# A change to a kernel

A Trainium2 kernel in Tile. Each change is traced through the code before it is run; then its result is given, and at the end why.

## The inputs

From the reference program:

~~~python
D_MODEL = 1024
BATCH = 1
SEQ = 256
DEPTH = 2
N_MIXERS = 2
N_HEADS = 16
HEAD_DIM = D_MODEL // N_HEADS
MOBA_BLOCK = 256
MOBA_TOPK = 3
Q_CHUNK = 32
ROPE_THETA = 10000.0
CONV_WIDTH = 3
D_FF = 2816
RMS_EPS = 1e-6
NEG_INF = -1e30
N_CONV_LAYERS = (DEPTH + 1) // 2
N_ATTN_LAYERS = DEPTH // 2
POOL_WINDOWS = (2, 4, 8, 16)
POOL_GROUP = D_MODEL // 8
POOL_WIDTH = POOL_GROUP * len(POOL_WINDOWS)
SSM_D_INNER = D_MODEL
SSM_HEAD_DIM = 64
SSM_HEADS = SSM_D_INNER // SSM_HEAD_DIM
SSM_GROUPS = 2
SSM_STATE = 128
SSM_CONV = 4
SSM_CHUNK = 128
SSM_CONV_DIM = SSM_D_INNER + 2 * SSM_GROUPS * SSM_STATE
EVEN_IN = POOL_WIDTH + SSM_D_INNER + SSM_CONV_DIM + SSM_HEADS
EVEN_MIX = POOL_WIDTH + SSM_D_INNER
FOX_HEADS = 8
FOX_HEAD_DIM = 64
FOX_WIDTH = FOX_HEADS * FOX_HEAD_DIM
MLA_HEADS = 8
MLA_NOPE = 64
MLA_ROPE = 32
MLA_V = 64
MLA_Q_RANK = 512
MLA_KV_RANK = 256
ODD_IN = 3 * FOX_WIDTH + FOX_HEADS + MLA_Q_RANK + MLA_KV_RANK + MLA_ROPE
ATTN_BLOCK = 128
LN_EPS = 1e-5
def setup_inputs(seed=0):
    out = dict(first_inputs(seed))
    for name, value in second_inputs(seed + 1).items():
        if name != "x":
            out[name + "_2"] = value
    return out
def setup_inputs(seed=0):
    import zlib
    import numpy as np
    out = dict(_drawn_inputs(seed))
    spreads = {}
    factors = {'ffn_norm': 3.149,
     'pool_scale_2': 3.271,
     'conv_b_2': 8.0,
     'q_norm_w_2': 8.0,
     'kv_norm_w_2': 8.0,
     'fgate_b_2': 36.136}
    for name, (base, spread) in spreads.items():
        noise = np.random.default_rng([zlib.crc32(name.encode()), seed]).standard_normal(out[name].shape)
        drawn = base * np.exp(spread * noise) if base else spread * noise
        out[name] = __import__('jax').numpy.asarray(drawn.astype(out[name].dtype))
    for name, factor in factors.items():
        out[name] = (out[name] * factor).astype(out[name].dtype)
    return out
~~~

## The kernel

This version passes the check below. Parts that the changes do not touch are left out, as marked.

~~~python
import math
from contextlib import ExitStack
import numpy as np
import concourse.bass as bass
import concourse.tile as tile
from concourse import mybir
from concourse._compat import with_exitstack
F32 = mybir.dt.float32
F32R = mybir.dt.float32r
AF = mybir.ActivationFunctionType
ALU = mybir.AluOpType
AX = mybir.AxisListType
PSUM = bass.MemoryType.PSUM
P = 128
T = 256
D = 1024
KD = 8
FF = 2816
MF = 22
RMS_EPS = 1e-6
LN_EPS = 1e-5
ALPHA = 4.0 ** 0.25
NEG = -1e30
CHUNK = 2048
PIECE = 1024
NB = 9
LOOK = 8
def _plan():
    pieces = []
    def col(name, ks, c0, w=P):
        pieces.append([(name, k, ((c0, c0 + w),)) for k in ks])
    def ffn_conv(l):
        for m in range(MF):
            col(f"up{l}", range(KD), m * P)
            col(f"up{l}", range(KD), FF + m * P)
    def ffn_glu(l):
        for m in range(MF):
            col(f"gate{l}", range(KD), m * P)
            col(f"lift{l}", range(KD), m * P)
    def down(name):
        for m in range(KD):
            for ks in (range(0, 8), range(8, 16), range(16, 22)):
                col(name, ks, m * P)
    def tok(name, c0, w, kt):
        for k in range(0, kt, 2):
            for half in range(w // 512):
                pieces.append([(name, k + i, ((c0 + half * 512, c0 + half * 512 + 512),)) for i in range(2)])
    for j in range(KD):
        for base in (D, 2 * D, 0):
            col("sc_in", range(KD), base + j * P)
    for m in range(KD):
        col("sc_out", range(KD), m * P)
    ffn_conv(0)
    down("down0")
    tok("qkv", 2 * D, 512, KD)
    for j in range(KD):
        col("qkv", range(KD), j * P)
        col("qkv", range(KD), D + j * P)
        if 2 <= j < 6:
            pieces.append([("qkv", 2 * j - 4 + i, ((2 * D + 512, 3 * D),)) for i in range(2)])
    for m in range(KD):
        col("wo", range(KD), m * P)
    ffn_conv(1)
    down("down1")
    for name in EVEN_ORDER:
        if name[0] == "u":
            pieces.append([("even_in", 2 * int(name[1]) + i, ((0, 512),)) for i in range(2)])
        else:
            col("even_in", range(KD), EVEN_COL[name], 16 if name == "dt" else P)
    pieces.append([("pool", g, ((0, P),)) for g in range(4)])
    for m in range(0, KD, 2):
        pieces.append([("even_out", k, ((i * P, i * P + P),)) for i in (m, m + 1) for k in range(4)])
    for m in range(KD):
        col("even_out", range(4, 12), m * P)
    ffn_glu(0)
    down("down2")
    for c0 in ODD_TILES[:6]:
        col("odd_in", range(KD), c0)
    tok("odd_in", 1024, 512, KD)
    pieces.append([("odd_in", k, ((2312, 2344),) * 3 + ((1536, 1544),)) for k in range(KD)])
    for m in range(0, 4, 2):
        pieces.append([("uq", k, tuple((h * 96, h * 96 + 64) for h in (2 * i, 2 * i + 1)))
                       for i in (m, m + 1) for k in range(4)])
    pieces.append([("uq", k, tuple((h * 96 + 64, h * 96 + 96) for h in range(4 * i, 4 * i + 4)))
                   for i in range(2) for k in range(4)])
    pieces.append([("ukv", k, tuple((h * P, h * P + 64) for h in (2 * i, 2 * i + 1)))
                   for i in range(4) for k in range(2)])
    pieces.append([("ukv", k, tuple((h * P + 64, h * P + P) for h in range(8))) for k in range(2)])
    for c0 in ODD_TILES[6:]:
        col("odd_in", range(KD), c0)
    for m in range(KD):
        col("odd_out", ODD_ORDER, m * P)
    ffn_glu(1)
    down("down3")
    return pieces
EVEN_COL = {}
for _j in range(8):
    EVEN_COL[f"z{_j}"] = 512 + _j * P
for _j in range(12):
    EVEN_COL[f"c{_j}"] = 1536 + _j * P
EVEN_COL["dt"] = 3072
EVEN_ORDER = "z0 z1 z2 c8 c9 c10 dt c11 c0 z3 c1 u0 c2 z4 u1 c3 z5 u2 c4 z6 u3 c5 z7 c6 c7".split()
SEG_AT = (14, 14, 15, 15, 20, 20, 21, 21)
MUL_AT = (16, 17, 18, 19, 22, 24, 26, 27)
SILU_AT = {}
ODD_CQ = [1544 + j * P for j in range(4)]
ODD_CKV = [2056 + j * P for j in range(2)]
ODD_TILES = ODD_CQ + ODD_CKV
ODD_ORDER = (4, 5, 6, 7, 0, 1, 2, 3)
for _j in range(4):
    ODD_TILES = ODD_TILES + [_j * P, 512 + _j * P]
def _width(unit):
    return sum(b - a for a, b in unit[2])
PLAN = _plan()
WIDTHS = [sum(_width(u) for u in piece) for piece in PLAN]
def _chunks():
    out, cur, tot = [], [], 0
    for i, w in enumerate(WIDTHS):
        cap = PIECE if len(out) < 4 else CHUNK
        if cur and tot + w > cap:
            out.append((cur, tot))
            cur, tot = [], 0
        cur.append(i)
        tot += w
    out.append((cur, tot))
    return out
CHUNKS = _chunks()
PARS = [("mix0", 8), ("sc_w0", 8), ("sc_w1", 8), ("sc_w2", 8), ("ffn0", 8), ("mix1", 8), ("ffn1", 8), ("final", 8)]
# ... lines 129 to 138 left out
NPAR = _o
WIN = 2 * P + 16
CSTS = [("ident", P), ("tri", P), ("ones", P), ("cos", T), ("sin", T), ("cos2", T), ("sin2", T), ("rot", P),
# ... lines 142 to 146 left out
NCST = _o
KEEP = COFF["mask"]
LATE = COFF["win"]
@with_exitstack
def _core(ctx: ExitStack, tc: tile.TileContext, ws, xT, par_d, cst_d, out_d, stop=99):
    nc = tc.nc
    PE, ACT, DVE = nc.tensor, nc.scalar, nc.vector
    const = ctx.enter_context(tc.tile_pool(name="const", bufs=1))
    wpool = ctx.enter_context(tc.tile_pool(name="wpool", bufs=1))
    acts = ctx.enter_context(tc.tile_pool(name="acts", bufs=1))
    tmp = ctx.enter_context(tc.tile_pool(name="tmp", bufs=2))
    pp = ctx.enter_context(tc.tile_pool(name="pp", bufs=1, space=PSUM))
    class Stream:
        def __init__(self):
            self.off = self.nload = self.nprep = self.nget = 0
            self.raw, self.made, self.where, self.half = {}, [], {}, []
            for ci, (ids, tot) in enumerate(CHUNKS):
                o = 0
                for i in ids:
                    self.where[i] = (ci, o)
                    o += WIDTHS[i]
        def load(self):
            if self.nload >= len(CHUNKS):
                return
            ids, tot = CHUNKS[self.nload]
            t = wpool.tile([P, CHUNK], F32, name="raw", bufs=3)
            nc.sync.dma_start(t[:, :tot], ws[self.off:self.off + P * tot].rearrange("(p c) -> p c", p=P))
            self.off += P * tot
            self.raw[self.nload] = t
            self.nload += 1
        def prep(self):
            i = self.nprep
            ci, o = self.where[i]
            w = WIDTHS[i]
            raw = self.raw[ci][:, o:o + w]
            hi = wpool.tile([P, PIECE], F32R, name="whi", bufs=NB)
            lo = wpool.tile([P, PIECE], F32R, name="wlo", bufs=NB)
            ACT.activation(hi[:, :w], raw, AF.Copy)
            self.made.append((hi, lo))
            self.half.append((i, ci, raw, hi[:, :w], lo[:, :w]))
            self.nprep += 1
        def low(self):
            for i, ci, raw, hi, lo in self.half:
                DVE.tensor_tensor(lo, raw, hi.bitcast(F32), op=ALU.subtract)
                if i == CHUNKS[ci][0][-1]:
                    del self.raw[ci]
                    self.load()
            self.half = []
        def high(self, most=1, ahead=LOOK):
            while most > 0 and self.nprep < min(self.nget + ahead, len(PLAN)):
                self.prep()
                most -= 1
        def fill(self, most=1, ahead=LOOK):
            self.high(most, ahead)
            self.low()
        def get(self, *names):
            i = self.nget
            assert PLAN[i][0][0] in names, (i, PLAN[i][0], names)
            self.fill(1, 1)
            hi, lo = self.made[i]
            self.made[i] = None
            self.nget += 1
            units, o = [], 0
            for u in PLAN[i]:
                w = _width(u)
                units.append((hi[:, o:o + w], lo[:, o:o + w]))
                o += w
            return units
    W = Stream()
    par = const.tile([P, NPAR], F32, name="par")
    cst = const.tile([P, KEEP], F32, name="cst")
    def pc(name, j=0, n=1):
        return par[:, POFF[name] + j:POFF[name] + j + n]
    def cc(name, a=0, b=None):
        w = dict(CSTS)[name]
        return cst[:, COFF[name] + a:COFF[name] + (w if b is None else b)]
    x = [acts.tile([P, T], F32, name=f"x{k}") for k in range(KD)]
    nc.sync.dma_start(par[:, 0:64], par_d[:, 0:64])
    for k in range(KD):
        nc.sync.dma_start(x[k], xT[:, k, :])
        if k == 1:
            W.load()
        if k == 5:
            W.load()
    W.load()
    nc.sync.dma_start(cst, cst_d[:, :KEEP])
    nc.gpsimd.dma_start(par[:, 64:NPAR], par_d[:, 64:NPAR])
    eps_r = const.tile([P, 1], F32, name="eps_r")
    eps_l = const.tile([P, 1], F32, name="eps_l")
    one1 = const.tile([P, 1], F32, name="one1")
    dummy = const.tile([P, 1], F32, name="dummy")
    DVE.memset(eps_r, RMS_EPS)
    DVE.memset(eps_l, LN_EPS)
    DVE.memset(one1, 1.0)
    identr = const.tile([P, P], F32R, name="identr")
    maskr = const.tile([P, 3 * P], F32R, name="maskr")
    maskTr = const.tile([P, 3 * P], F32R, name="maskTr")
    sel16r = const.tile([P, 16], F32R, name="sel16r")
    sel8r = const.tile([P, 8], F32R, name="sel8r")
    def consts_late():
        t = wpool.tile([P, CHUNK], F32, name="raw", bufs=3)
        nc.sync.dma_start(t[:, :LATE - KEEP], cst_d[:, KEEP:LATE])
        ACT.activation(identr, cc("ident"), AF.Copy)
        for n, d in (("mask", maskr), ("maskT", maskTr), ("sel16", sel16r), ("sel8", sel8r)):
            ACT.activation(d, t[:, COFF[n] - KEEP:COFF[n] - KEEP + dict(CSTS)[n]], AF.Copy)
    def bank():
        return pp.tile([P, 512], F32, name="ps", bufs=8)
    def t256(name="cv", bufs=4):
        return tmp.tile([P, T], F32, name=name, bufs=bufs)
    def mm3(out, wunit, op, start, stop):
        wh, wl = wunit
        xh, xl = op
        PE.matmul(out, lhsT=wh, rhs=xh, start=start, stop=False)
        PE.matmul(out, lhsT=wh, rhs=xl, start=False, stop=False)
        PE.matmul(out, lhsT=wl, rhs=xh, start=False, stop=stop)
    def tt(out, a, b, op=ALU.mult):
        DVE.tensor_tensor(out, a, b, op=op)
    def stt(out, a, s, b, op0, op1):
        DVE.scalar_tensor_tensor(out, a, s, b, op0=op0, op1=op1)
    def split(src, hi, lo, scale=None):
        if scale is None:
            ACT.activation(hi, src, AF.Copy)
            tt(lo, src, hi.bitcast(F32), ALU.subtract)
        else:
            ACT.activation(hi, src, AF.Copy, scale=scale)
            stt(lo, src, scale, hi.bitcast(F32), ALU.mult, ALU.subtract)
    def table(f, after):
        ACT.activation(dummy, after[:, 0:1], f, scale=0.0)
    def bcast(cols, n, name):
        dg = tmp.tile([P, 4, P], F32, name="diag", bufs=1)[:, :n, :]
        tt(dg, cc("ident").unsqueeze(1).to_broadcast([P, n, P]), cols.unsqueeze(2).to_broadcast([P, n, P]))
        ps = bank()
        def go():
            PE.matmul(ps[:, :n * P], lhsT=cc("ones"), rhs=dg.rearrange("p a b -> p (a b)"), start=True, stop=True)
            outs = []
            for i in range(n // 2):
                o = t256(f"bc_{name}{i}", 1)
                if i:
                    DVE.tensor_copy(o, ps[:, i * T:(i + 1) * T])
                else:
                    ACT.activation(o, ps[:, i * T:(i + 1) * T], AF.Copy)
                outs.append(o)
            return outs
        return go
    def colsum(ps, i, terms):
        for t in range(2):
            for n, a in enumerate(terms):
                PE.matmul(ps[:, 2 * i + t:2 * i + t + 1], lhsT=a[:, t * P:(t + 1) * P], rhs=one1,
                          start=n == 0, stop=n == len(terms) - 1)
    def small(name, n=2):
        return tmp.tile([P, n], F32, name=name, bufs=1)
    def rstd(out, var, eps):
        n = var.shape[1]
        sd, t = small("sd", n), small("sdt", n)
        ACT.activation(sd, var, AF.Sqrt, bias=eps)
        DVE.tensor_scalar(var, var, scalar1=eps, scalar2=-0.5, op0=ALU.add, op1=ALU.mult)
        DVE.reciprocal(out, sd)
        tt(t, out, out)
        tt(t, t, var)
        stt(out, t, 1.5, out, ALU.add, ALU.mult)
    def pairs(pool, name, n, w=T):
        return [(pool.tile([P, w], F32R, name=f"{name}h{k}"), pool.tile([P, w], F32R, name=f"{name}l{k}")) for k in range(n)]
    class Rms:
        lift_at = 4
        cols = T
        def __init__(self, g, keep=False):
            self.g, self.keep, self.sq = g, keep, {}
            self.full = pairs(acts, "xg", KD, T + 2)
            self.xg = [(h[:, :T], l[:, :T]) for h, l in self.full]
            self.op = self.xg
        def high(self, k):
            ACT.activation(self.xg[k][0], x[k], AF.Copy, scale=pc(self.g, k))
            self.sq[k] = t256("sq", 3)
            ACT.activation(self.sq[k], x[k], AF.Square)
        def mid(self, k):
            pass
        def low(self, k):
            stt(self.xg[k][1], x[k], pc(self.g, k), self.xg[k][0].bitcast(F32), ALU.mult, ALU.subtract)
            sq = self.sq.pop(k)
            if k == 0:
                self.acc = t256("sacc", 1)
                self.first = sq
            elif k == 1:
                tt(self.acc, self.first, sq, ALU.add)
            elif k < KD - 1:
                tt(self.acc, self.acc, sq, ALU.add)
            else:
                self.last = sq
        def stats(self):
            ps = bank()
            colsum(ps, 0, [self.acc, self.last])
            self.rcol, var = small("rcol"), small("lvar")
            DVE.tensor_scalar(var, ps[:, 0:2], scalar1=1.0 / D, scalar2=None, op0=ALU.mult)
            rstd(self.rcol, var, eps_r)
            self.go = bcast(self.rcol, 2, "r")
        def spread(self):
            self.rb, = self.go()
        def norm(self, k):
            y = x[k] if self.keep else t256()
            stt(y, x[k], pc(self.g, k), self.rb, ALU.mult, ALU.mult)
            split(y, *self.op[k])
        def lift(self, ps, out):
            tt(out, ps[:, :T], self.rb)
    class Ln:
        lift_at = 8
        cols = T + 2
        def __init__(self, g, last=False):
            self.g, self.last_one, self.sq = g, last, {}
            self.first = self.accz = self.accq = None
            if not last:
                self.full = pairs(acts, "xg", KD, T + 2)
                self.op = [(h[:, :T], l[:, :T]) for h, l in self.full]
                for k in range(KD):
                    h, l = (a[:, T:] for a in self.full[k])
                    gb = par[:, POFF[g] + 2 * k:POFF[g] + 2 * k + 2]
                    ACT.activation(h, gb, AF.Copy)
                    tt(l, gb, h.bitcast(F32), ALU.subtract)
        def add(self, k, ps, scaled=False):
            self.scaled = scaled
            if k < 3:
# ... lines 367 to 370 left out
                if k == 2:
                    cps = bank()
                    colsum(cps, 0, [x[0], x[1]])
                    col = small("ccol")
                    ACT.activation(col, cps[:, 0:2], AF.Copy, scale=1.0 / T)
                    self.go = bcast(col, 2, "c")
                return
            if k == 3:
                self.cb, = self.go()
                self.shift(k)
            tt(x[k], x[k], ps, ALU.add)
            self.high(k)
            if k + 1 < KD:
                self.shift(k + 1)
        def shift(self, k):
            if self.scaled:
                tt(x[k], x[k], self.cb, ALU.subtract)
            else:
                stt(x[k], x[k], ALPHA, self.cb, ALU.mult, ALU.subtract)
        def mid(self, k):
            if 3 <= k < 6:
                tt(x[k - 3], x[k - 3], self.cb, ALU.subtract)
                self.high(k - 3)
        def low(self, k):
            if k >= 3:
                self.use(k)
            if 3 <= k < 6:
                self.use(k - 3)
        def high(self, k):
            if not self.last_one:
                ACT.activation(self.full[k][0][:, :T], x[k], AF.Copy, scale=pc(self.g, 2 * k))
            self.sq[k] = t256("sq", 3)
            ACT.activation(self.sq[k], x[k], AF.Square)
# ... lines 404 to 419 left out
        def stats(self):
            ps = bank()
            colsum(ps, 0, [self.accz, x[KD - 1]])
            colsum(ps, 1, [self.accq, self.last])
            m, m2, var, rc = small("lm"), small("lm2"), small("lvar"), small("lrc", 4)
            DVE.tensor_scalar(m, ps[:, 0:2], scalar1=1.0 / D, scalar2=None, op0=ALU.mult)
            tt(m2, m, m)
            stt(var, ps[:, 2:4], 1.0 / D, m2, ALU.mult, ALU.subtract)
            DVE.tensor_scalar(var, var, scalar1=0.0, scalar2=None, op0=ALU.max)
            rstd(rc[:, 0:2], var, eps_l)
            stt(rc[:, 2:4], m, -1.0, rc[:, 0:2], ALU.mult, ALU.mult)
            self.go = bcast(rc, 4, "l")
        def spread(self):
            self.rb, self.mb = self.go()
        def norm(self, k):
            a = t256()
            tt(a, x[k], self.rb)
            tt(a, a, self.mb, ALU.add)
            if self.last_one:
                ACT.activation(x[k], a, AF.Identity, scale=pc(self.g, 2 * k), bias=pc(self.g, 2 * k + 1))
                nc.sync.dma_start(out_d[:, k, :], x[k])
                return
            h, l = self.op[k]
            ACT.activation(h, a, AF.Identity, scale=pc(self.g, 2 * k), bias=pc(self.g, 2 * k + 1))
            ACT.activation(x[k], a, AF.Identity, scale=pc(self.g, 2 * k), bias=pc(self.g, 2 * k + 1))
            tt(l, x[k], h.bitcast(F32), ALU.subtract)
        def lift(self, ps, out):
            wb = tmp.tile([P, 2], F32, name="wb", bufs=2)
            DVE.tensor_copy(wb, ps[:, T:T + 2])
            tt(out, ps[:, :T], self.rb)
            stt(out, self.mb, wb[:, 0:1], out, ALU.mult, ALU.add)
            DVE.tensor_scalar(out, out, scalar1=wb[:, 1:2], scalar2=None, op0=ALU.add)
    late = [None]
    def run(f):
        if f is not None:
            f()
    def step(evac, i, src, fill=1):
        have = W.nprep - W.nget
        if fill and have < 3:
            W.fill(1)
        if fill:
            W.high(fill + (have < LOOK - 1 and i % 3 == 0))
        part = evac(i, src) or ()
        a, b, c, d = (tuple(part) + (None,) * 4)[:4]
        old = late[0] or (None, None)
        run(a)
        run(old[0])
        run(b)
        W.low()
        run(old[1])
        late[0] = (c, d)
    def flush():
        old = late[0] or (None, None)
        late[0] = None
        run(old[0])
        run(old[1])
    def block(got, op, cols=T, hook=None, banks=None, at=0):
        pss = [bank() for _ in got] if banks is None else banks
        n = len(op)
        for k in range(n):
            for m, us in enumerate(got):
                mm3(pss[m][:, at:at + cols], us[k], op[k], k == 0, k == n - 1)
            if hook is not None:
                hook(k)
        return pss
    def seam(names, nm, evac, g0=3, g1=3, at=(1, 3)):
        def hook(k):
            if k == at[0]:
                nm.stats()
            if k == at[1]:
                nm.spread()
        pss = block([W.get(*names) for _ in range(g0)], [(h[:, :nm.cols], l[:, :nm.cols]) for h, l in nm.full], nm.cols, hook)
        lifted = []
        for k in range(KD):
            if k == nm.lift_at:
                for m in range(g0):
                    lifted.append(t256())
                    nm.lift(pss[m], lifted[m])
            nm.norm(k)
        if nm.lift_at >= KD:
            for m in range(g0):
                lifted.append(t256())
                nm.lift(pss[m], lifted[m])
        pss = block([W.get(*names) for _ in range(g1)], nm.op)
        for m in range(g0):
            step(evac, m, lifted[m])
        for m in range(g1):
            step(evac, g0 + m, pss[m][:, :T])
        return g0 + g1
    def proj(names, i0, n, op, evac, pieces=1, hook=None, pre=None):
        kt = len(op)
        for i in range(i0, i0 + n):
            ps = bank()
            k = 0
            for p in range(pieces):
                for u in W.get(*names):
                    mm3(ps[:u[0].shape[1], :T], u, op[k], k == 0, k == kt - 1)
                    k += 1
                if p < pieces - 1:
                    W.fill(2 if p else 1)
            run(pre)
            step(evac, i, ps[:, :T])
            if hook is not None:
                hook(i)
    def group(names, i0, n, op, evac, hook=None):
        pss = block([W.get(*names) for _ in range(n)], op, hook=hook)
        for m in range(n):
            step(evac, i0 + m, pss[m][:, :T])
    def residual(nm):
        def evac(m, ps):
            def a():
                if m == KD - 2:
                    table(AF.Sqrt, x[m - 2])
                if isinstance(nm, Ln):
                    nm.add(m, ps)
                else:
                    tt(x[m], x[m], ps, ALU.add)
                    nm.high(m)
            return a, lambda: nm.mid(m), lambda: nm.low(m)
        return evac
    def ffn_pool(f):
        def go(l, nm, nxt):
            with tc.tile_pool(name="ffn", bufs=1) as fp:
                f(pairs(fp, "hid", MF), l, nm, nxt)
        return go
    @ffn_pool
    def ffn_conv(hid, l, nm, nxt):
        hold = {}
        def evac(i, src):
            m, up = divmod(i, 2)
            j = m + MF * up
            c = t256()
            def a():
                ACT.activation(c, src, AF.Copy, scale=pc(f"fw{l}2", j))
                stt(c[:, 1:], src[:, :T - 1], pc(f"fw{l}1", j), c[:, 1:], ALU.mult, ALU.add)
            def b():
                stt(c[:, 2:], src[:, :T - 2], pc(f"fw{l}0", j), c[:, 2:], ALU.mult, ALU.add)
            def silu():
                s = t256("sg", 2)
                ACT.activation(s, c, AF.Silu)
                hold[m] = s
            def mult():
                tt(c, c, hold.pop(m))
            return (a, b, mult, lambda: split(c, *hid[m])) if up else (a, b, silu, None)
        n = seam([f"up{l}"], nm, evac)
        proj([f"up{l}"], n, 2 * MF - n, nm.op, evac)
        flush()
        proj([f"down{l}"], 0, KD, hid, residual(nxt), pieces=3)
        flush()
    @ffn_pool
    def ffn_glu(hid, l, nm, nxt):
        hold = {}
        def evac(i, src):
            m, up = divmod(i, 2)
            if not up:
                def a():
                    s = t256("sg", 2)
                    ACT.activation(s, src, AF.Silu)
                    hold[m] = s
                return a,
            c = t256()
            return lambda: tt(c, src, hold.pop(m)), None, None, lambda: split(c, *hid[m])
        names = [f"gate{l}", f"lift{l}"]
        n = seam(names, nm, evac, g0=5, g1=3, at=(2, 4))
        proj(names, n, 2 * MF - n, nm.op, evac)
        flush()
        proj([f"down{2 + l}"], 0, KD, hid, residual(nxt), pieces=3)
        flush()
    def finish_with_x():
        for k in range(KD):
            nc.sync.dma_start(out_d[:, k, :], x[k])
    table(AF.Sqrt, one1)
    W.fill(1)
    n0 = Rms("mix0")
    for k in range(KD):
        n0.high(k)
        n0.low(k)
        if k in (1, 3, 5):
            W.fill(1)
    W.fill(2)
    consts_late()
    with tc.tile_pool(name="sc", bufs=1) as sp:
        sco = pairs(sp, "sco", KD)
        hold = {}
        def sc_evac(i, src):
            j, part = divmod(i, 3)
            if part == 0:
                c = t256()
                hold["c"] = c
                return lambda: ACT.activation(c, src, AF.Copy),
            if part == 1:
                c = hold.pop("c")
                y = t256("sg", 2)
                hold["y"] = y
                def a():
                    tt(c, c, src)
                    ACT.activation(y, c, AF.Copy, scale=pc("sc_w2", j))
                def c1():
                    stt(y[:, 1:], c[:, :T - 1], pc("sc_w1", j), y[:, 1:], ALU.mult, ALU.add)
                    stt(y[:, 2:], c[:, :T - 2], pc("sc_w0", j), y[:, 2:], ALU.mult, ALU.add)
                return a, None, c1
            y = hold.pop("y")
            return None, lambda: tt(y, y, src), None, lambda: split(y, *sco[j])
        n = seam(["sc_in"], n0, sc_evac)
        proj(["sc_in"], n, 24 - n, n0.op, sc_evac)
        flush()
        n1 = Rms("ffn0")
        proj(["sc_out"], 0, KD, sco, residual(n1))
        flush()
    if stop == 1:
        return finish_with_x()
    n2 = Rms("mix1")
    ffn_conv(0, n1, n2)
    if stop == 2:
        return finish_with_x()
    def scores(q, k, j, extra):
        sc = [bank() for _ in range(2)]
        n = len(q)
        for h in range(2):
            PE.matmul(sc[h][:, :3 * P], lhsT=identr, rhs=maskr, start=True, stop=False)
            if extra is not None:
                extra(sc[h][:, :3 * P], 2 * j + h)
        for i in range(n):
            for c, qt, kt in ((0, 0, 0), (1, 1, 0), (2, 1, 1)):
                for h in range(2):
                    (qa, q0, rows), (ka, k0, _) = q[i][h], k[i][h]
                    PE.matmul(sc[h][:, c * P:(c + 1) * P], lhsT=qa[q0:q0 + rows, qt * P:(qt + 1) * P],
                              rhs=ka[k0:k0 + rows, kt * P:(kt + 1) * P], start=False, stop=i == n - 1 and c == 2)
        return sc
    class Heads:
        def __init__(self, pool, o, lag=(3, 2, 1, 1)):
            self.pool, self.o, self.lag = pool, o, lag
            self.tick = 0
            self.todo = []
        def put(self, rank, f, lag):
            self.todo.append((self.tick + lag, rank, len(self.todo), f))
        def odd(self, f, lag=1):
            self.put(4, f, lag)
        def pre(self):
            now = [t for t in self.todo if t[1] == 0 and t[0] <= self.tick + 1]
            self.todo = [t for t in self.todo if t not in now]
            for t in now:
                t[3]()
        def go(self, *_):
            self.pre()
            self.tick += 1
            due = sorted((t for t in self.todo if t[0] <= self.tick), key=lambda t: (t[1], t[0], t[2]))
            now, ranks = [], set()
            for t in due:
                if t[1] not in ranks:
                    ranks.add(t[1])
                    now.append(t)
            self.todo = [t for t in self.todo if t not in now]
            for t in now:
                t[3]()
        def all(self):
            while self.todo:
                self.go()
        def add(self, j, oj, v, q, k, scale, extra=None, fq=None):
            pool = self.pool
            def sc():
                ps = scores(q, k, j, extra)
                mx, nmx, sm = (tmp.tile([P, 4], F32, name=n, bufs=2) for n in ("mx", "nmx", "smx"))
# ... lines 683 to 691 left out
                p = pool.tile([P, 2, 3 * P], F32, name="p", bufs=3)
# ... lines 693 to 696 left out
                def nrm():
                    DVE.reciprocal(sm, sm)
                    for h in range(2):
                        DVE.tensor_scalar(p[:, h, 0:P], p[:, h, 0:P], scalar1=sm[:, h:h + 1], scalar2=None, op0=ALU.mult)
                        DVE.tensor_scalar(p[:, h, P:3 * P], p[:, h, P:3 * P], scalar1=sm[:, 2 + h:3 + h], scalar2=None, op0=ALU.mult)
                    self.put(1, tr, 1 + self.lag[2])
                def tr():
                    pts = []
                    for h in range(2):
# ... lines 706 to 708 left out
                        pt = pool.tile([P, 3 * P], F32, name="pt", bufs=4)
# ... lines 710 to 716 left out
            def pv(pts):
                ps = bank()
                cs = [slice((2 * j + h) * 64, (2 * j + h) * 64 + 64) for h in range(2)]
                rows = [slice(64 * h, 64 * h + 64) for h in range(2)]
                for h in range(2):
                    PE.matmul(ps[rows[h], 0:P], lhsT=v[:, 0, cs[h]], rhs=pts[h][:, 0:P], start=True, stop=True)
                for h in range(2):
                    PE.matmul(ps[rows[h], P:T], lhsT=v[:, 0, cs[h]], rhs=pts[h][:, P:T], start=True, stop=False)
                for h in range(2):
                    PE.matmul(ps[rows[h], P:T], lhsT=v[:, 1, cs[h]], rhs=pts[h][:, T:3 * P], start=False, stop=True)
                split(ps[:, :T], *self.o[oj])
            self.put(3, sc, self.lag[0])
    with tc.tile_pool(name="att1", bufs=1) as ap:
        cosr = ap.tile([P, T], F32, name="cosr")
        sinr = ap.tile([P, T], F32, name="sinr")
        v = ap.tile([P, 2, D], F32, name="v")
# ... lines 733 to 736 left out
        def rope_evac(j, src):
            src = src.rearrange("p (a b) -> p a b", a=2)
            sw = ap.tile([P, 2, T], F32, name="sw", bufs=1)
            qk = ap.tile([P, 2, T], F32, name="qk", bufs=4)
            def a():
                for r0, r1 in ((0, 32), (32, 0), (64, 96), (96, 64)):
                    ACT.activation(sw[r0:r0 + 32], src[r1:r1 + 32], AF.Copy)
                tt(qk, src, cs2)
            def b():
                tt(sw, sw, sn2)
                tt(qk, qk, sw, ALU.add)
                if j == KD - 1:
                    hq.lag = (2, 2, 1, 1)
                hq.add(j, j, v, *([[(qk[:, n], 64 * h, 64) for h in range(2)]] for n in range(2)), 0.125)
            return a, b
        def values(us, half, kk, pss):
            for i in range(2):
                k = kk + i
# ... lines 755 to 766 left out
        pss = [bank() for _ in range(2)]
# ... lines 768 to 770 left out
        pss = [bank() for _ in range(2)]
# ... lines 772 to 802 left out
    def soft(out, xx, shape, name, op, op1):
        G = nc.gpsimd
        a, e, z, z2, q = (tmp.tile(shape, F32, name=name + c, bufs=1) for c in "aezyq")
# ... lines 806 to 818 left out
    def spread_cols(dup, c, n):
        G = nc.gpsimd
        G.memset(dup, 0.0)
        G.tensor_copy(dup[:, :, 0:n], c)
        G.tensor_copy(dup[:, :, 32:32 + n], c)
    def cumulate(dup, c, n, pool, name, blocks):
# ... lines 825 to 828 left out
        rows = pool.tile([P, 3 * P], F32R, name=name + "r")
        full = tmp.tile([P, T], F32R, name="cumf", tag="sg", bufs=2)
# ... lines 831 to 838 left out
        cols = pool.tile([P, 2, n], F32, name=name + "c")
        DVE.tensor_copy(cols.rearrange("p a b -> p (a b)"), cps[:, :2 * n])
        return rows, cols
    def to_tokens(rows, n, at):
        ps = bank()
        for t in range(2):
            PE.transpose(ps[:, t * n:(t + 1) * n], rows[at:at + n, t * P:(t + 1) * P], cc("ident")[at:at + n, at:at + n])
        return ps[:, :2 * n].rearrange("p (t h) -> p t h", t=2)
    with tc.tile_pool(name="even", bufs=1) as ep:
        bc = [ep.tile([P, T], F32, name=f"bc{i}") for i in range(4)]
        xs = [ep.tile([P, T], F32, name=f"xs{i}") for i in range(8)]
        zs = [ep.tile([P, T], F32, name=f"zs{i}") for i in range(8)]
        po = pairs(ep, "po", 4)
        xdt = ep.tile([P, 2, D], F32, name="xdt")
        cbt = [ep.tile([P, 3 * P], F32, name=f"cbt{g}") for g in range(2)]
        dt, da = (ep.tile([P, 2, 16], F32, name=n) for n in ("dt", "da"))
        aneg = ep.tile([P, 16], F32, name="aneg")
        duw = ep.tile([P, 2, P], F32, name="duw")
        win = ep.tile([P, 4 * WIN], F32, name="win")
        nc.sync.dma_start(win, cst_d[:, LATE:])
        def conv_evac(j, src):
            c = bc[j - 8] if j >= 8 else xs[j]
            def a():
                ACT.activation(c, src, AF.Identity, scale=pc("cw3", j), bias=pc("cb", j))
                for s, wn in ((1, "cw2"), (2, "cw1"), (3, "cw0")):
                    stt(c[:, s:], src[:, :T - s], pc(wn, j), c[:, s:], ALU.mult, ALU.add)
            return a, None, None if j in SILU_AT else lambda: ACT.activation(c, c, AF.Silu)
        dtr = tmp.tile([P, 2, 16], F32, name="dtr", bufs=1)
        def dt_evac(_, src):
            dtf = t256()
            def c():
                tt(dtr, to_tokens(dtf, 16, 0), pc("dt_bias", 0, 16).unsqueeze(1).to_broadcast([P, 2, 16]), ALU.add)
                ACT.activation(aneg, pc("a_log", 0, 16), AF.Exp)
                soft(dt, dtr, [P, 2, 16], "sp", ALU.max, ALU.add)
            return lambda: ACT.activation(dtf[:16], src[:16], AF.Copy), None, c
        def in_evac(n, src):
            name = EVEN_ORDER[n]
            if name == "dt":
                return dt_evac(0, src)
            j = int(name[1:])
            if name[0] == "z":
                return lambda: ACT.activation(zs[j], src, AF.Silu),
            return conv_evac(j, src)
        def xdt_of(j):
            def f():
                ps = bank()
                for t in range(2):
                    PE.transpose(ps[:, t * P:(t + 1) * P], xs[j][:, t * P:(t + 1) * P], cc("ident"))
                tt(xdt[:, :, j * P:(j + 1) * P].rearrange("p t (h c) -> p t h c", h=2),
                   ps[:, :T].rearrange("p (t h c) -> p t h c", t=2, h=2),
                   dt[:, :, 2 * j:2 * j + 2].unsqueeze(3).to_broadcast([P, 2, 2, 64]))
            return f
        def cb_of(g):
            def f():
                ps = bank()
                bmt, cmt = bc[g], bc[2 + g]
                PE.matmul(ps[:, 0:T], lhsT=bmt[:, 0:P], rhs=cmt, start=True, stop=True)
                PE.matmul(ps[:, T:3 * P], lhsT=bmt[:, P:T], rhs=cmt[:, P:T], start=True, stop=True)
                ACT.activation(cbt[g], ps[:, :3 * P], AF.Copy)
            return f
        cum = {}
        def decay():
            stt(da, dt, -1.0, aneg.unsqueeze(1).to_broadcast([P, 2, 16]), ALU.mult, ALU.mult)
            dup = duw
            cum["dup"] = dup
            spread_cols(dup, da, 16)
        def running():
            cum["rows"], cum["cols"] = cumulate(cum["dup"], da, 16, ep, "ss", ((0, 0, T), (T, P, T)))
            cum["neg"] = ep.tile([P, 2, 16], F32, name="ssn")
            DVE.tensor_scalar(cum["neg"], cum["cols"], scalar1=-1.0, scalar2=None, op0=ALU.mult)
# ... lines 909 to 911 left out
        def ssd(j):
            g = j // 4
            mts = []
            def seg():
                for h in (2 * j, 2 * j + 1):
                    ps = bank()
                    lh = sel16r[:, h:h + 1].to_broadcast([P, P])
                    PE.matmul(ps[:, :3 * P], lhsT=identr, rhs=maskTr, start=True, stop=False)
                    PE.matmul(ps[:, :3 * P], lhsT=lh, rhs=cum["rows"], start=False, stop=True)
                    e = ep.tile([P, 3 * P], F32, name="ee", bufs=5)
                    ACT.activation(e[:, 0:T], ps[:, 0:T], AF.Exp, bias=cum["neg"][:, 0, h:h + 1])
                    ACT.activation(e[:, T:3 * P], ps[:, T:3 * P], AF.Exp, bias=cum["neg"][:, 1, h:h + 1])
                    mts.append(e)
            def mul():
                for e in mts:
                    tt(e, e, cbt[g])
            def ydot():
# ... lines 929 to 937 left out
                y = ep.tile([P, T], F32, name="yt", bufs=2)
                ys[j] = y
                stt(y, xs[j], pc("d_skip", j), ps[:, :T], ALU.mult, ALU.add)
            def gated():
                y = ys.pop(j)
                tt(y, y, zs[j])
                h = ep.tile([P, T], F32R, name=f"yoh{j}", tag=f"xs{j}")
                l = ep.tile([P, T], F32R, name=f"yol{j}", tag=f"zs{j}")
# ... lines 946 to 959 left out
        def u_part(kk):
# ... lines 961 to 968 left out
            if kk == 3:
                us_["u"] = [[ep.tile([P, T], F32, name=f"u{t}{i}", tag=f"bc{2 * t + i}") for i in range(2)] for t in range(2)]
# ... lines 971 to 973 left out
        def pool_of(g):
            def f():
                ps = bank()
                u0, u1 = (us_["u"][t][g // 2][:, g % 2 * P:g % 2 * P + P] for t in range(2))
                m = win[:, g * WIN:(g + 1) * WIN]
                PE.matmul(ps[:, 0:P], lhsT=u0, rhs=m[:, 0:P], start=True, stop=True)
                PE.matmul(ps[:, P:T], lhsT=u1, rhs=m[:, P + 16:], start=True, stop=False)
                PE.matmul(ps[:, P:P + 16], lhsT=u0, rhs=m[:, P:P + 16], start=False, stop=True)
                split(ps[:, :T], *po[g])
            return f
        sd_ = [ssd(j) for j in range(8)]
        jobs = {}
        def at(name, f, n=0):
            jobs.setdefault(EVEN_ORDER.index(name) + n, []).append(f)
        at("c11", cb_of(0), 3)
# ... lines 989 to 998 left out
        for j in range(8):
            for f, n in zip(sd_[j], (SEG_AT[j], MUL_AT[j], MUL_AT[j] + 1, MUL_AT[j] + 2)):
                jobs.setdefault(n, []).append(f)
        def hook(i):
            for f in jobs.get(i, ()):
                f()
# ... lines 1005 to 1020 left out
        def pooled_evac(i, ps):
            def c():
                for n in range(2):
                    stt(x[2 * i + n], x[2 * i + n], ALPHA, ps[:, n * T:(n + 1) * T], ALU.mult, ALU.add)
            return None, None, c
# ... lines 1026 to 1037 left out
        def out_stats():
            ps = bank()
            colsum(ps, 0, [yacc, gate["last"]])
            rcol, var = small("rcol"), small("lvar")
            DVE.tensor_scalar(var, ps[:, 0:2], scalar1=1.0 / D, scalar2=None, op0=ALU.mult)
            rstd(rcol, var, eps_r)
            ev["go"] = bcast(rcol, 2, "r")
        def out_evac(m, ps):
            t = t256()
            def a():
                tt(t, ps, ev["rb"])
                n5.add(m, t, scaled=True)
            return a, lambda: n5.mid(m), lambda: n5.low(m)
        def stats_hook(k):
            if k == 3:
                out_stats()
        table(AF.Sqrt, yacc)
        G5 = 3
        pss = block([W.get("even_out") for _ in range(G5)], yo, hook=stats_hook)
# ... lines 1057 to 1071 left out
    with tc.tile_pool(name="odd", bufs=1) as ap:
        vf, vm = (ap.tile([P, 2, 512], F32, name=n) for n in ("vf", "vm"))
        krr = ap.tile([P, T], F32, name="krr")
        qr = [ap.tile([P, T], F32, name=f"qr{i}") for i in range(2)]
        qn = [ap.tile([P, T], F32, name=f"qn{i}") for i in range(4)]
        kn = [ap.tile([P, T], F32, name=f"kn{i}") for i in range(4)]
# ... lines 1078 to 1081 left out
        def lat_evac(i, src):
            nm = "q" if i < 4 else "k"
            def a():
                split(src, *o[i], scale=pc("q_norm", i) if i < 4 else pc("kv_norm", i - 4))
                sq = t256("sq", 3)
                ACT.activation(sq, src, AF.Square)
                if i in (0, 4):
                    lat["first"] = sq
                elif i in (1, 5):
                    lat["acc" + nm] = t256({"q": "sacc", "k": "zacc"}[nm], 1)
                    tt(lat["acc" + nm], lat["first"], sq, ALU.add)
                else:
                    tt(lat["acc" + nm], lat["acc" + nm], sq, ALU.add)
            def stat():
# ... lines 1096 to 1098 left out
                rc = ap.tile([P, 2], F32, name="rc" + nm)
# ... lines 1100 to 1104 left out
                def fin():
                    lat["rb" + nm], = go()
                hq.odd(fin, 3)
            return a, None, (lambda: hq.odd(stat, 2)) if i in (3, 5) else None
        def rotate(src, dst):
            r = bank()
            PE.matmul(r[:, :T], lhsT=cc("rot"), rhs=src, start=True, stop=True)
            t = t256("sg", 2)
            tt(t, r[:, :T], cc("sin2"))
            tt(dst, src, cc("cos2"))
            tt(dst, dst, t, ALU.add)
        flr = tmp.tile([P, 2, 8], F32, name="flr", bufs=1)
        lf = ap.tile([P, 2, 8], F32, name="lf")
        def kr_evac(i, src):
            raw, fl = t256(), t256()
            def a():
                ACT.activation(raw[0:96], src[0:96], AF.Copy)
                ACT.activation(raw[96:P], src[0:32], AF.Copy)
                ACT.activation(fl[96:104], src[96:104], AF.Copy)
                hq.odd(lambda: rotate(raw, krr), 2)
                hq.odd(forget, 2)
            def forget():
                tt(flr, to_tokens(fl, 8, 96), pc("fgate_b", 0, 8).unsqueeze(1).to_broadcast([P, 2, 8]), ALU.add)
                soft(lf, flr, [P, 2, 8], "ls", ALU.min, ALU.subtract)
                hq.odd(lambda: spread_cols(cum["dup"], lf, 8), 3)
                hq.odd(do_cum, 8)
            return a,
        fcol = ap.tile([P, 4, 4], F32, name="fcol")
        def do_cum():
            cum["rows"], cols = cumulate(cum["dup"], lf, 8, ap, "fx", ((0, 0, P), (P, 0, T)))
            for t in range(2):
                DVE.tensor_copy(fcol[:, :, 2 * t:2 * t + 2], cols[:, t, :].rearrange("p (j h) -> p j h", h=2))
        cum["dup"] = ap.tile([P, 2, P], F32, name="fxd")
        n = seam(["odd_in"], n6, lat_evac, g0=3, g1=3)
        flush()
        def fox_extra(out, h):
            PE.matmul(out, lhsT=sel8r[:, h:h + 1].to_broadcast([P, P]), rhs=cum["rows"], start=False, stop=False)
        def fox_evac(i, src):
            j, isk = divmod(i, 2)
            q = ap.tile([P, T], F32, name="qkr", bufs=4)
            def a():
                ACT.activation(q, src, AF.Copy)
                qk[i] = q
                if isk:
                    hq.add(j, j, vf, *([[(qk[2 * j + n], 64 * h, 64) for h in range(2)]] for n in range(2)), 0.125,
                           extra=fox_extra, fq=lambda j: fcol[:, j, :])
            return a,
# ... lines 1152 to 1227 left out
def _stream(inp):
    w = _weights(inp)
    out = []
    for ids, _ in CHUNKS:
        cols = [w[name][k * P:(k + 1) * P, a:b] for i in ids for name, k, rs in PLAN[i] for a, b in rs]
        out.append(np.concatenate(cols, axis=1).ravel())
    return np.concatenate(out)
def _params(inp):
    def cols(v):
        return np.ascontiguousarray(v.reshape(-1, P).T)
    def rows(v):
        return np.broadcast_to(v.reshape(1, -1), (P, v.size))
# ... lines 1240 to 1266 left out
    low = np.where(i[None, :] <= i[:, None], f(0), f(NEG))
# ... lines 1268 to 1271 left out
    def table(half):
        inv = np.power(f(10000.0), -(np.arange(half, dtype=f) / f(half)))
        ang = pos.astype(f)[None, :] * inv[i % half][:, None]
        return np.cos(ang).astype(f), np.sin(ang).astype(f)
# ... lines 1276 to 1300 left out
def _arrays(inputs):
    inp = {k: np.asarray(v) for k, v in inputs.items()}
    xT = np.ascontiguousarray(inp["x"][0].T.reshape(KD, P, T).transpose(1, 0, 2))
    return {"ws": _stream(inp), "xT": xT, "par": np.ascontiguousarray(_params(inp)), "cst": np.ascontiguousarray(_constants())}
def kernel(**inputs):
# ... lines 1306 to 1309 left out
    for name, a in _arrays(inputs).items():
        arrays[f"in_{name}"] = a
        args.append(nc.dram_tensor(f"in_{name}", a.shape, mybir.dt.from_np(a.dtype), kind="ExternalInput").ap())
    out = nc.dram_tensor("out_0", (P, KD, T), F32, kind="ExternalOutput").ap()
# ... lines 1314 to 1316 left out
    got = r.results[0]["out_0"]
    return np.ascontiguousarray(got.transpose(1, 0, 2).reshape(D, T).T)[None]
~~~

## The check

Each version is built for the chip and then run in the instruction-level simulator with its race detector on. The run must end, and the outputs must be finite and agree with the reference within bounds. A version can fail by a data race, a semaphore race, a deadlock, NaN or inf, wrong values, a read of memory that it has not written, or a refusal by the build. The simulator fills memory that was never written with NaN and refuses most reads of bytes that still belong to an earlier tile. Tile gives a tile its slot at its first write; tiles of one tag take their slots in the order in which the code first writes them, while other ready work may be reordered; a deadlock over slots is found when the kernel is built.

## Change 1, to the kernel above

~~~diff
--- before.py
+++ after.py
@@ -45,9 +45,10 @@
         for k in range(0, kt, 2):
             for half in range(w // 512):
                 pieces.append([(name, k + i, ((c0 + half * 512, c0 + half * 512 + 512),)) for i in range(2)])
-    for j in range(KD):
-        for base in (D, 2 * D, 0):
-            col("sc_in", range(KD), base + j * P)
+    for k in range(0, KD, 2):
+        pieces.append([("sc_in", k + i, tuple((c0, c0 + P) for c0 in SC_TILES[:SC0])) for i in range(2)])
+    for c0 in SC_TILES[SC0:]:
+        col("sc_in", range(KD), c0)
     for m in range(KD):
         col("sc_out", range(KD), m * P)
     ffn_conv(0)
@@ -93,6 +94,8 @@
     ffn_glu(1)
     down("down3")
     return pieces
+SC0 = 4
+SC_TILES = [base + j * P for j in range(KD) for base in (D, 2 * D, 0)]
 EVEN_COL = {}
 for _j in range(8):
     EVEN_COL[f"z{_j}"] = 512 + _j * P
@@ -116,7 +119,7 @@
 def _chunks():
     out, cur, tot = [], [], 0
     for i, w in enumerate(WIDTHS):
-        cap = PIECE if len(out) < 4 else CHUNK
+        cap = PIECE if len(out) < 6 else CHUNK
         if cur and tot + w > cap:
             out.append((cur, tot))
             cur, tot = [], 0
@@ -224,13 +227,10 @@
     nc.sync.dma_start(par[:, 0:64], par_d[:, 0:64])
     for k in range(KD):
         nc.sync.dma_start(x[k], xT[:, k, :])
-        if k == 1:
+        if k in (1, 4, 7):
             W.load()
-        if k == 5:
-            W.load()
-    W.load()
     nc.sync.dma_start(cst, cst_d[:, :KEEP])
-    nc.gpsimd.dma_start(par[:, 64:NPAR], par_d[:, 64:NPAR])
+    nc.sync.dma_start(par[:, 64:NPAR], par_d[:, 64:NPAR])
     eps_r = const.tile([P, 1], F32, name="eps_r")
     eps_l = const.tile([P, 1], F32, name="eps_l")
     one1 = const.tile([P, 1], F32, name="one1")
@@ -310,19 +310,24 @@
         lift_at = 4
         cols = T
         def __init__(self, g, keep=False):
-            self.g, self.keep, self.sq = g, keep, {}
+            self.g, self.keep, self.sq, self.terms = g, keep, {}, None
             self.full = pairs(acts, "xg", KD, T + 2)
             self.xg = [(h[:, :T], l[:, :T]) for h, l in self.full]
             self.op = self.xg
-        def high(self, k):
+        def high(self, k, sq=None):
             ACT.activation(self.xg[k][0], x[k], AF.Copy, scale=pc(self.g, k))
-            self.sq[k] = t256("sq", 3)
-            ACT.activation(self.sq[k], x[k], AF.Square)
+            self.sq[k] = sq or t256("sq", 3)
+            if sq is not None and k % 2:
+                tt(sq, x[k], x[k])
+            else:
+                ACT.activation(self.sq[k], x[k], AF.Square)
         def mid(self, k):
             pass
         def low(self, k):
             stt(self.xg[k][1], x[k], pc(self.g, k), self.xg[k][0].bitcast(F32), ALU.mult, ALU.subtract)
             sq = self.sq.pop(k)
+            if self.terms:
+                return
             if k == 0:
                 self.acc = t256("sacc", 1)
                 self.first = sq
@@ -334,7 +339,7 @@
                 self.last = sq
         def stats(self):
             ps = bank()
-            colsum(ps, 0, [self.acc, self.last])
+            colsum(ps, 0, self.terms or [self.acc, self.last])
             self.rcol, var = small("rcol"), small("lvar")
             DVE.tensor_scalar(var, ps[:, 0:2], scalar1=1.0 / D, scalar2=None, op0=ALU.mult)
             rstd(self.rcol, var, eps_r)
@@ -482,24 +487,26 @@
             if hook is not None:
                 hook(k)
         return pss
-    def seam(names, nm, evac, g0=3, g1=3, at=(1, 3)):
+    def seam(names, nm, evac, g0=3, g1=3, at=(1, 3), got=None, pool=None):
         def hook(k):
             if k == at[0]:
                 nm.stats()
             if k == at[1]:
                 nm.spread()
-        pss = block([W.get(*names) for _ in range(g0)], [(h[:, :nm.cols], l[:, :nm.cols]) for h, l in nm.full], nm.cols, hook)
-        lifted = []
+        got = got or [W.get(*names) for _ in range(g0)]
+        pss = block(got, [(h[:, :nm.cols], l[:, :nm.cols]) for h, l in nm.full], nm.cols, hook)
+        lifted = [pool.tile([P, T], F32, name=f"lift{m}") for m in range(g0)] if pool else [None] * g0
+        def lift():
+            for m in range(g0):
+                if lifted[m] is None:
+                    lifted[m] = t256()
+                nm.lift(pss[m], lifted[m])
         for k in range(KD):
             if k == nm.lift_at:
-                for m in range(g0):
-                    lifted.append(t256())
-                    nm.lift(pss[m], lifted[m])
+                lift()
             nm.norm(k)
         if nm.lift_at >= KD:
-            for m in range(g0):
-                lifted.append(t256())
-                nm.lift(pss[m], lifted[m])
+            lift()
         pss = block([W.get(*names) for _ in range(g1)], nm.op)
         for m in range(g0):
             step(evac, m, lifted[m])
@@ -589,16 +596,18 @@
         for k in range(KD):
             nc.sync.dma_start(out_d[:, k, :], x[k])
     table(AF.Sqrt, one1)
-    W.fill(1)
     n0 = Rms("mix0")
-    for k in range(KD):
-        n0.high(k)
-        n0.low(k)
-        if k in (1, 3, 5):
-            W.fill(1)
-    W.fill(2)
-    consts_late()
     with tc.tile_pool(name="sc", bufs=1) as sp:
+        got = []
+        n0.terms = [sp.tile([P, T], F32, name=f"sq{k}") for k in range(KD)]
+        for k in range(KD):
+            n0.high(k, n0.terms[k])
+            n0.low(k)
+            if k % 2:
+                W.fill(1)
+                got += W.get("sc_in")
+        got = [[tuple(a[:, m * P:(m + 1) * P] for a in u) for u in got] for m in range(SC0)]
+        W.fill(2)
         sco = pairs(sp, "sco", KD)
         hold = {}
         def sc_evac(i, src):
@@ -620,7 +629,8 @@
                 return a, None, c1
             y = hold.pop("y")
             return None, lambda: tt(y, y, src), None, lambda: split(y, *sco[j])
-        n = seam(["sc_in"], n0, sc_evac)
+        n = seam(["sc_in"], n0, sc_evac, g0=SC0, g1=3, at=(6, 7), got=got, pool=sp)
+        consts_late()
         proj(["sc_in"], n, 24 - n, n0.op, sc_evac)
         flush()
         n1 = Rms("ffn0")
~~~

### Trace

1. The hunks in order.
 - `_plan`: the first four sc_in tiles become 4 pieces, each with 2 k-units of 4×128 columns; the other 20 tiles keep one piece each.
 - `SC0`, `SC_TILES` are new module names.
 - `_chunks`: the small cap holds for the first 6 chunks.
 - Load order: `W.load()` after x1, x4, x7; the second `par` DMA moves from gpsimd to sync.
 - `Rms`: `terms`, an optional `sq` tile, and odd squares on DVE.
 - `seam`: `got` and `pool` arguments, and a `lift()` closure.
 - Start: squares in pool `sp`, pieces fetched inside the loop, `consts_late()` moved after the seam.

2. Plan and layout. `SC_TILES` is j-major with bases D, 2D, 0, so its first four are D, 2D, 0, D+128. `_plan()` runs at `PLAN = _plan()`, after `SC_TILES` is defined. Each new piece holds units (k, 4 ranges) of width 512, total 1024 = PIECE. `_stream` concatenates for each unit `w[name][k*P:(k+1)*P, a:b]` over the ranges, so unit k is [tile0|tile1|tile2|tile3]. `get` cuts the piece into two units of 512. After four gets `got` has 8 units in order k=0..7, and `a[:, m*P:(m+1)*P]` gives tile m. `block` reads `us[k]` as the (hi, lo) tuple. The layout agrees. Piece count: 24 before, 4+20 now; the columns consumed are 4 in `got`, 3 by g1, then 24−7=17 by `proj`: 20 pieces. It agrees.

3. Chunks. Every early piece is 1024 wide, so with cap 1024 chunks 0..5 hold one piece each. From chunk 6, two pieces each. `load` uses `t[:, :tot]` of a CHUNK-wide tile; `ws` offsets follow the same `CHUNKS`. The closing test `i == CHUNKS[ci][0][-1]` holds for single-piece chunks.

4. Raw slots. Tag "raw" has 3 buffers. Three loads up front: chunks 0, 1, 2. Each `low` finishing a chunk issues the next load. Formerly `consts_late` took a fourth raw tile in the order; now it does so after the seam. Does its tile block? At that point three raw loads are outstanding, some chunk partly prepped. The const tile waits for the oldest raw tile's release, which needs that chunk's prep. Are those preps written in the code before `consts_late`? After the three up front, loads happen only in `low` after a chunk is consumed, so always exactly 3 live chunks stand unconsumed, the oldest perhaps partly prepped: the const tile is then the fourth in tag order and waits for the oldest of those chunks, whose last prep comes after it in program order. In the old code, the same: after fill(2) three unconsumed chunks live, and `consts_late` followed. The const DMA sits on the SP queue and the ACT activations `identr` etc. sit on ACT. Is there a cycle? The const tile waits for the release of oldest chunk c, whose last reader is `DVE.tensor_tensor(lo, raw, ...)` and ACT copy of raw; the ACT copy in program order follows the const ACT activations, which wait on the const DMA. On a strictly program-ordered ACT this is a cycle; yet Tile reorders ready work, so the copies of c may go ahead of the blocked const activations. The old code had the identical shape: 3 live raws, const tile fourth, and it builds.

5. Does that reordering still have room now? The prep of chunk c needs whi/wlo slots (NB=9) and those are released by matmuls. After the seam, count the pieces: got 4 + g1 3 = 7 gets. `fill(2)` gives preps up to 4+2=6; the three gets in g1 call `fill(1, 1)`, which preps only if nprep < nget+1, so nprep reaches 7 by the third. Then step m=0 has have = 0 <3: fill(1), high(1 + (0<7 and i%3==0)) = 2, then low. Step 1: have=3, high(1). Step 2: 4, high 1. Step 3: i=3, have 5, high 2. Step 4: 7, high 1 capped at nget+8=15. So nprep=15 after step 4. Thereafter `min` holds at 15. Pieces 0..14 prepped; chunks: 0–5 pieces 0–5, chunk 6 = 6,7, 7 = 8,9, 8 = 10,11, 9 = 12,13, 10 = 14,15. Chunk 10 is half prepped, with piece 15 pending. Live raws: chunks 10, 11, 12. The const tile waits for piece 15's ACT copy and DVE subtract. Piece 15 writes whi slot of tile index 15, NB=9: it needs piece 6 released. Piece 6 is g1's last weights, read by the g1 block matmuls already issued. Piece 15's `prep` occurs in `proj`, at the first step after nget=8.

6. What stands between the const tile and piece 15's prep in program order? The first `proj` trip: `W.get` of piece 7, matmuls on `n0.op`, then `step`, whose `W.high` preps piece 15. None depends on `identr`, `maskr` or the other late constants; scores and `cumulate` come much later. ACT's const copies have no path into piece 15. The copy of `identr` reads `cst`, not the raw tile, so it is ready early. The order on tag "raw" is load 12, const, then load 13; load 13 follows piece 15's low, so it comes after const in the code. Const waits for chunk 10; load 13 waits for chunk 11 released. No circle, provided the blocked activations do not bar ready ones, as with the old placement: there nprep was 5 with chunk cap 1024 for four, and const waited for the oldest of three unconsumed chunks in exactly that way. This closes as ready work being reordered past blocked work.

7. Early gets. In the loop at k=1: `W.fill(1)` preps piece 0 (nget+8), `get` calls fill(1,1): nprep 1 < min(0+1) false; nget 1. Each trip: one prep, one get. k=7: nprep=4, nget=4. Loads by then: 3+4 = 7 chunks. whi slots used 4 plus 2 = 6, then 7 ≤ 9: no pressure before the block runs. Pieces 0–3 stay live through `block`, and pieces 9..12 need slots of 0..3; they are prepped in steps after both blocks. It closes.

8. `Rms.high`: `sq or t256` — truth test on a tile object. If a tile defines length it is nonzero; unprinted otherwise. `self.terms` is a nonempty list. Odd squares by `tt(sq, x[k], x[k])`: two SBUF inputs in one quadrant, legal. `low` returns early after popping. `stats` passes 8 terms: each of two columns accumulates 8 matmuls, group t=0 finished before t=1 starts, so the bank's cleared bits harm nothing finished. lhsT is [128,128], rhs `one1` F32: same forms as before.

9. Seam hook at (6,7): `stats` after k=6, `spread` after k=7; the go closure is made by stats. `bcast` reads `cc("ident")` and `cc("ones")` from `cst`, DMAed. `norm` needs `self.rb`, set at k=7 within the block. PSUM: 4 banks in block + stats + bcast = 6 ≤ 8; then g1 takes 3 banks, and the lifted ones are read at k=4 before g1.

10. `lift()` at k=4 writes `lift0..3` in `sp`, four distinct tags bufs=1, each read by steps 0..3. `norm` writes `self.op[k]` which the block read; the WAR is tracked. In `sc_evac`, m=0..6: part 0,1,2,0,1,2,0; tile order D,2D,0 matches. lifted as SBUF src is legal. t256 "cv" has 4 buffers: lifted no longer uses it; `norm` with keep False uses t256 in rotation, and `hold["c"]` lives only a step or so.

11. Space: `sp` gains 8 sq + 4 lift KiB = 12 KiB beside sco's 16 KiB; "sc" closes before "ffn", whose hid takes 44 KiB in 22 pairs, so the scoped peak stays below the later pool's. `par` on sync: `par[:, 64:]`'s first use is later and tracked.

12. Forecast: the version should pass. The riskiest access is the late raw tile in `consts_late`, fourth in its tag; the closing line is that `W.high` in the first `proj` trip preps piece 15 without touching any late constant.

Verdict before the run: it passes the check (chance of passing: 77 in 100).

### Result

The version passed the check.

## Why change 1 passed

A near version deadlocked:

~~~text
DeadlockException: Deadlock detected!
Tile cv_371 (needed by I-372, InstTensorScalarPtr from kernel.py::265) is waiting for a slot of tag 'cv' (without tag= or offset=, a tile's tag is its name) of pool 'tmp' (bufs=4); all of that tag's slots are held by cv_363, cv_365, cv_367, cv_369.
Tile whi_503 (needed by I-505, InstActivation from kernel.py::187) is waiting for a slot of tag 'whi' (without tag= or offset=, a tile's tag is its name) of pool 'wpool' (bufs=9); all of that tag's slots are held by whi_185, whi_188, whi_387, whi_466, whi_472, whi_475, whi_484, whi_491, whi_500.
[cut]
~~~

From that version to this one:

~~~diff
--- before.py
+++ after.py
@@ -488,5 +488,5 @@
                 hook(k)
         return pss
-    def seam(names, nm, evac, g0=3, g1=3, at=(1, 3), got=None):
+    def seam(names, nm, evac, g0=3, g1=3, at=(1, 3), got=None, pool=None):
         def hook(k):
             if k == at[0]:
@@ -496,15 +496,16 @@
         got = got or [W.get(*names) for _ in range(g0)]
         pss = block(got, [(h[:, :nm.cols], l[:, :nm.cols]) for h, l in nm.full], nm.cols, hook)
-        lifted = []
+        lifted = [pool.tile([P, T], F32, name=f"lift{m}") for m in range(g0)] if pool else [None] * g0
+        def lift():
+            for m in range(g0):
+                if lifted[m] is None:
+                    lifted[m] = t256()
+                nm.lift(pss[m], lifted[m])
         for k in range(KD):
             if k == nm.lift_at:
-                for m in range(g0):
-                    lifted.append(t256())
-                    nm.lift(pss[m], lifted[m])
+                lift()
             nm.norm(k)
         if nm.lift_at >= KD:
-            for m in range(g0):
-                lifted.append(t256())
-                nm.lift(pss[m], lifted[m])
+            lift()
         pss = block([W.get(*names) for _ in range(g1)], nm.op)
         for m in range(g0):
@@ -629,5 +630,5 @@
             y = hold.pop("y")
             return None, lambda: tt(y, y, src), None, lambda: split(y, *sco[j])
-        n = seam(["sc_in"], n0, sc_evac, g0=SC0, g1=3, at=(6, 7), got=got)
+        n = seam(["sc_in"], n0, sc_evac, g0=SC0, g1=3, at=(6, 7), got=got, pool=sp)
         consts_late()
         proj(["sc_in"], n, 24 - n, n0.op, sc_evac)
~~~

The place that could most easily break is the `cv` tag, where `t256` has `bufs=4`. With `lift_at = 4`, `seam` runs `norm(0)` to `norm(3)`, fills four lifted tiles, then runs `norm(4)` to `norm(7)`, and each `norm` with `keep` False takes one more `cv` tile.

In the near version, `lifted.append(t256())` with `g0=SC0` took all four slots. Those tiles are read only by the `step` calls, whose first evac, `ACT.activation(c, src, AF.Copy)`, itself writes a `cv` tile that comes after `norm`'s tiles in the tag. `norm(4)` therefore waits for readers that wait behind it. The message shows this: `cv_371`, needed by an InstTensorScalarPtr (likely the `stt` in `norm`), waits while `cv_363`, `cv_365`, `cv_367`, `cv_369` (likely the lifted tiles) hold every slot. `whi_503` is likely a consequence: the second group's weights stay held while its matmuls lack `nm.op`.

This version passes `pool=sp` and makes `pool.tile([P, T], F32, name=f"lift{m}")`: four tags outside `cv`, leaving all its slots to `norm`. The kernel before the change had `g0=3`, so one `cv` slot was left to rotate. The rule, from the message and Tile's slot order: tiles held until later code must leave a slot for what that code needs first.

On a chip. No chip run of this version is shown, and a pass in the simulator leaves that open.

The trace in hindsight. The forecast was right, but the decisive point gets only one clause, in step 10: "lifted no longer uses it". The trace never counts four lifted tiles against four `cv` slots, and step 12 names `consts_late` as the riskiest access.

Step 6's "there nprep was 5" is false: the old start ran `W.fill(1)`, three fills at k = 1, 3, 5, then `W.fill(2)`, which is 6. Step 6's "load 13 waits for chunk 11 released" is also false: the tag shares its slots, so the const tile's or chunk 12's release serves too.

Step 8 left `sq or t256` open and step 6 assumed blocked activations do not bar ready ones; the pass settles both for this build. The other counts hold on recount.

To carry over. When a change raises the number of tiles of one tag that stay live across a loop, count them against `bufs` and check that the loop's own tiles of that tag still have a slot before the first reader of the held ones.
